# A change to a kernel

A Trainium2 kernel in raw Bass. Each change is traced through the code before it is run; then its result is given, and at the end why.

## The inputs

From the reference program:

~~~python
D_MODEL = 1024
BATCH = 1
SEQ = 256
DEPTH = 1
N_MEM = 256
HEAD_DIM = 64
FOX_HEADS = D_MODEL // HEAD_DIM
FOX_W = FOX_HEADS * HEAD_DIM
SB_HEADS = D_MODEL // HEAD_DIM
SB_W = SB_HEADS * HEAD_DIM
LRU_W = D_MODEL
LRU_BLOCKS = D_MODEL // HEAD_DIM
LRU_BW = LRU_W // LRU_BLOCKS
LRU_CONV = 4
LRU_C = 8.0
MEM_HEADS = 4
MEM_HD = D_MODEL // MEM_HEADS
MEM_W = MEM_HEADS * MEM_HD
N_BRANCH = 4
BRANCH_W = D_MODEL
D_FF = ((8 * D_MODEL // 3 + 255) // 256) * 256
FFN_CONV = 3
Q_BLOCK = 128
EPS = 1e-6
N_IN = 3 * FOX_W + FOX_HEADS + 2 * LRU_W + 3 * SB_W + MEM_W + N_BRANCH * D_MODEL
DEPTH_2 = 2
GRID_W = 64
CTX_LEN = 256
N_HEADS = 8
N_KV_HEADS = 2
HEAD_DIM_2 = 128
Q_PER_KV = N_HEADS // N_KV_HEADS
ROPE_THETA = 10000.0
GLA_HEADS = 4
GLA_DK = D_MODEL // 2 // GLA_HEADS
GLA_DV = D_MODEL // GLA_HEADS
GLA_RANK = 16
GLA_TAU = 16.0
GLA_CHUNK = 64
CONV_CH = D_MODEL
CONV_WIDTH = 31
D_FF_2 = -(-8 * D_MODEL // (3 * 256)) * 256
ALPHA = (2.0 * DEPTH_2) ** 0.25
def setup_inputs(seed=0):
    out = dict(first_inputs(seed))
    for name, value in second_inputs(seed + 1).items():
        if name != "x":
            out[name + "_2"] = value
    return out
def setup_inputs(seed=0):
    import zlib
    import numpy as np
    out = dict(_drawn_inputs(seed))
    spreads = {}
    factors = {'attn_norm_g': 6.676,
     'mem_norm_g': 8.0,
     'fox_q_norm_g': 8.0,
     'fox_k_norm_g': 8.0,
     'lru_conv_b': 5.65,
     'lru_b_a': 8.0,
     'lru_b_x': 8.0,
     'mem_q_norm_g': 8.0,
     'mem_k_norm_g': 8.0,
     'b_gate': 8.0,
     'ffn_norm_g': 4.93,
     'ffn_conv_b': 8.0,
     'ctx_2': 8.0,
     'c_ctx_2': 8.0,
     'b_ada_2': 6.706,
     'q_norm_2': 8.0,
     'k_norm_2': 8.0,
     'w_att_o_2': 7.4,
     'gla_w_a2_2': 8.0,
     'gla_b_a_2': 8.0,
     'gla_norm_2': 8.0,
     'conv_b_dw_2': 8.0,
     'conv_ln_g_2': 8.0,
     'conv_ln_b_2': 8.0}
    for name, (base, spread) in spreads.items():
        noise = np.random.default_rng([zlib.crc32(name.encode()), seed]).standard_normal(out[name].shape)
        drawn = base * np.exp(spread * noise) if base else spread * noise
        out[name] = jnp.asarray(drawn.astype(out[name].dtype))
    for name, factor in factors.items():
        out[name] = (out[name] * factor).astype(out[name].dtype)
    return out
~~~

## The kernel

This version passes the check below. Parts that the changes do not touch are left out, as marked.

~~~python
from contextlib import ExitStack
import numpy as np
import concourse.bass as bass
from concourse import mybir
F32 = mybir.dt.float32
BF16 = mybir.dt.bfloat16
U32 = mybir.dt.uint32
ALU = mybir.AluOpType
ACT = mybir.ActivationFunctionType
AX = mybir.AxisListType.X
P = 128
D = 1024
KC = D // P
S = 256
T2 = 2 * S
CTX = slice(0, S)
XS = slice(S, T2)
# ... lines 18 to 20 left out
EPS = 1e-6
# ... lines 22 to 24 left out
FW = 112
# ... lines 26 to 29 left out
ACT_SET_SIGMOID = 2
ACT_SET_LN_EXP = 6
# ... lines 32 to 35 left out
def first_column(layer):
    return 0 if layer < LAYERS - 1 else S
def norm_column(kind, layer):
    return 0 if kind == "ln_mixer" else first_column(layer)
def phases():
    full = KC * P
    out = [("prepare", 0, 1, []), ("forget", 0, 1, []),
           ("fox_first", 0, 1, [full] * 3), ("fox", 0, 7, [full] * 3), ("fox_last", 0, 1, []),
           ("lru_in", 0, 8, [full, full, 2 * P]),
           ("stick_first", 0, 1, [full] * 3), ("stick", 0, 7, [full] * 3), ("stick_last", 0, 1, []),
           ("memory_first", 0, 1, [full] * 6), ("memory", 0, 3, [full] * 6), ("memory_last", 0, 1, []),
           ("merge1", 0, 8, [full] * 8), ("out1", 0, 2, [full] * 4),
           ("norm_ffn1", 0, 1, []), ("up1", 0, 11, [full] * 4),
           ("down1", 0, 4, [full, full, 6 * P] * 2)]
    for l in range(LAYERS):
        out += [("ln_mixer", l, 1, []),
                ("attend_first", l, 1, [full] * 4), ("attend", l, 1, [full] * 6), ("attend_last", l, 1, [full] * 2),
# ... lines 53 to 55 left out
                ("ln_ffn", l, 1, []), ("up2", l, 11, [full] * 4),
                ("down2", l, 4, [full, full, 6 * P] * 2), ("post_ffn", l, 1, [])]
    return out
def column_layout(names_widths):
    at, out = 0, {}
    for name, width in names_widths:
# ... lines 62 to 75 stand in the diff
          ("strict_big", 3 * P), ("levels", len(LEVELS) * P), ("twice_ident", P), ("cos", S), ("sin", S),
          ("run_f", T2), ("run_b", T2)]
CCOL, N_CONSTS = column_layout(CONSTS)
EARLY_CONSTS = CCOL["mean128"]
# ... lines 80 to 84 left out
    def sem(self, name):
        if name not in self.sems:
            self.sems[name] = self.ctx.enter_context(self.nc.semaphore(name))
        return self.sems[name]
class Step:
    def __init__(self, tally, plan, number, turn):
        self.tally, self.plan, self.number, self.turn = tally, plan, number, turn
        self.made = {}
        self.layer = plan[number][1]
        kind = plan[number][0]
# ... lines 95 to 97 left out
        self.next = 0 if kind.endswith("_first") else turn + 1
# ... lines 99 to 104 left out
    def done(self, name, k=0):
        return self.tally.sem(name), (self.start(name) + (k + 1)) * self.unit(name)
    def before(self, name, k=0):
# ... lines 108 to 110 left out
    def earlier(self, name, k):
        counts = self.tally.counted.get(name, {})
        n = int(name in self.tally.primed) + sum(self.plan[p][2] * n for p, n in counts.items() if p < self.number)
        return self.tally.sem(name), max(1, n - k)
    def so_far(self, name):
        return self.tally.sem(name), self.start(name) + self.made.get(name, 0)
    def tick(self, name):
        self.made[name] = self.made.get(name, 0) + 1
        row = self.tally.seen.setdefault(name, {})
        row[self.number] = row.get(self.number, 0) + 1
        return self.tally.sem(name), self.unit(name)
def program(nc, params, consts, stream, ada, cond, x_in, mem_in, ctx_in, out, counted):
    plan = phases()
    with ExitStack() as ctx:
        tally = Tally(nc, ctx, counted)
        def sb(name, *shape):
            return ctx.enter_context(nc.sbuf_tensor(name, [P, *shape], F32))
        X = sb("X", KC, T2)
        H = sb("H", KC, T2)
        YG = sb("YG", 3 * KC * T2)
        MX = sb("MX", KC, T2)
        SQ = sb("SQ", KC, T2)
        WORK = sb("WORK", 6144)
        PR = sb("PR", N_PARAMS)
        CN = sb("CN", N_CONSTS)
        slots = sb("W", SLOTS, KC, P)
        W = [slots[:, u] for u in range(SLOTS)]
        small = sb("small", 64)
        MODS = [sb(f"MOD{l}", ADA_TILES, 2) for l in range(LAYERS)]
        ada_sums = sb("ada_sums", ADA_MERGE, 2)
        tile_sum = sb("tile_sum", T2)
        lru_c = sb("lru_c", KC)
        bank = [ctx.enter_context(nc.psum_tensor(f"bank{b}", [P, 512], F32)) for b in range(8)]
# ... lines 144 to 148 left out
        def const(name, width=P, rows=P, at=0):
            return CN[0:rows, CCOL[name] + at:CCOL[name] + at + width]
        def par(name, c=0, rows=P):
            return PR[0:rows, bass.ds(PCOL[name] + c, 1)]
        def work(at, *shape):
            n = int(np.prod(shape))
            v = WORK[:, at:at + n]
            if len(shape) == 2:
                v = v.rearrange("p (a b) -> p a b", a=shape[0])
            return v
        def wide(ap, n):
            return ap.broadcast_to([ap.shape[0], ap.shape[1], n])
        ident = const("ident")
# ... lines 162 to 167 left out
        rstd = work(4096, 2, 512)
        vt = work(5120, 4, P)
        kn2 = work(2560, 2, S)
        forget_f = sb("forget_f", S)
        ident_b = ctx.enter_context(nc.sbuf_tensor("ident_b", [P, P], BF16))
        causal_b = ctx.enter_context(nc.sbuf_tensor("causal_b", [P, P], BF16))
# ... lines 174 to 177 left out
        block = ctx.enter_context(nc.Block())
        def run(engine, bodies, prologue=None, ahead=(), heads=None):
# ... lines 180 to 193 stand in the diff
                        body(Step(tally, plan, number, 0))
                    else:
                        with engine.Fori(0, turns) as turn:
                            body(Step(tally, plan, number, turn))
                engine.drain().then_inc(tally.sem("phase_done"), 1)
        def soft_max(dve, s, k, logits, segments):
            dve.wait_ge(*s.done("logits", k))
            for j, (o, w) in enumerate(segments):
                mm = dve.tensor_reduce(rowmax[:, k % 2, j:j + 1], logits[:, o:o + w], AX, ALU.max, negate=True)
            mm.then_inc(*s.tick("rowmax"))
        def soft_exp(act, s, k, logits, segments):
            act.wait_ge(*s.done("rowmax", k))
            act.wait_ge(*s.before(f"transposed{k % 2}", k // 2))
            for j, (o, w) in enumerate(segments):
                e = act.activation(probs[:, k % 2, o:o + w], logits[:, o:o + w], ACT.Exp,
                                   bias=rowmax[:, k % 2, j:j + 1], accum_out=rowsum[:, k % 2, j:j + 1])
# ... lines 210 to 247 left out
        def attend_order(s):
            heads = attend_projections(s)
# ... lines 250 to 325 left out
        up_s = work(0, 2, T2)
        up_c = work(1024, 2, T2)
# ... lines 328 to 337 stand in the diff
                if not n:
                    continue
                s = Step(tally, plan, number, 0)
                for u, w in enumerate(widths):
                    slot = u % SLOTS
                    if last_use[slot]:
                        sp.wait_ge(tally.sem("unit"), last_use[slot])
                    sp.dma_start(W[slot][:, 0:w // P, :], stream[first + u, :, 0:w]
# ... lines 346 to 351 stand in the diff
                if turns > 1:
                    with sp.Fori(1, turns) as turn:
                        for u, w in enumerate(widths):
                            sp.wait_ge(tally.sem("unit"), turn * n + (first - n + u + 1))
                            sp.dma_start(W[u][:, 0:w // P, :], stream[turn * n + (first + u), :, 0:w]
# ... lines 357 to 360 left out
            sp.wait_ge(tally.sem("phase_done"), WORKERS * len(plan))
            sp.dma_start(out, X[:, :, XS]).then_inc(tally.sem("stored"), 16)
            sp.wait_ge(tally.sem("stored"), 16)
        @block.tensor
        def _(pe):
            follows = [("ln_ffn", 0), ("ln_ffn", 1), ("ln_mixer", 1)]
# ... lines 367 to 374 left out
            def project_tokens(s, u, outs, col0, tick=True):
                pe.wait_ge(*s.done(f"loaded{u}"))
                for t, o in enumerate(outs):
                    for c in range(KC):
                        m = pe.matmul(o, H[:, c, col0 + t * P:col0 + (t + 1) * P], W[u][:, c, :],
# ... lines 380 to 383 left out
            def mean_square(s, out_ap, cols, name):
                for c in range(KC):
                    pe.wait_ge(*s.done("squared", c))
# ... lines 387 to 397 stand in the diff
                o = [bank[7][64 * k:64 * k + 64, 0:S] for k in range(2)]
                for k in range(2):
# ... lines 400 to 412 left out
            def fox(s):
# ... lines 414 to 429 left out
                if s.projects:
                    pe.wait_ge(*s.before("rstd"))
# ... lines 432 to 435 left out
                    m.then_inc(*s.tick("variance"))
# ... lines 437 to 441 left out
            def lru_in(s):
# ... lines 443 to 452 left out
            def stick(s):
                if s.attends:
# ... lines 455 to 457 left out
                    rows = [slice(64 * k, 64 * k + 64) for k in range(2)]
# ... lines 459 to 524 left out
            def merge1(s):
# ... lines 526 to 570 left out
                    m = pe.matmul(bank[0][:, 0:T2 - c0], const("mean1024"), tile_sum[:, c0:T2], start=True, stop=True)
# ... lines 572 to 588 left out
            def attend(s):
# ... lines 590 to 592 left out
                for stage, i, part, parts in attend_order(s):
# ... lines 594 to 633 left out
                    elif stage == "logits":
                        g, kind, q = units[i]
# ... lines 636 to 662 left out
            def gla(s):
# ... lines 664 to 753 left out
                m.then_inc(*s.tick("variance"))
            def conv(s):
                cols = slice(first_column(s.layer), T2)
# ... lines 757 to 760 left out
                for b in range(2):
                    pe.wait_ge(*s.before(f"gate{b}"))
                    project(s, 2 + 2 * b, bank[2 + 2 * b][:, 0:n], cols)
                    pe.wait_ge(*s.before(f"mixed{b}"))
                    project(s, 3 + 2 * b, bank[3 + 2 * b][:, 0:n], cols, src=Y2[b])
            run(pe, {"prepare": prepare, "forget": forget, "fox": fox, "lru_in": lru_in,
                     "stick": stick,
                     "memory": memory, "merge1": merge1, "out1": out_tiles, "norm_ffn1": norm_ffn1, "up1": up,
                     "down1": down, "ln_mixer": layernorm, "attend": attend,
# ... lines 770 to 777 stand in the diff
                act.add_instruction(mybir.InstLoadActFuncSet(
                    act_func_set_id=which, name=nc.get_next_instruction_name(),
                    engine=mybir.EngineType.Activation, ins=[], outs=[]))
            def fence(s):
                act.wait_ge(*s.so_far("act"))
            def rsqrt(s, out_ap, mean_ap, tmp, factor=1.0, name="rstd", eps=EPS):
                act.activation(tmp, mean_ap, ACT.Ln, bias=eps).then_inc(*s.tick("act"))
                fence(s)
# ... lines 786 to 793 stand in the diff
                act.activation(y, bank[7][0:FW, 0:S], ACT.Identity, bias=par("bf", 0, FW)).then_inc(*s.tick("act"))
                fence(s)
                act.activation(e, y, ACT.Abs).then_inc(*s.tick("act"))
                fence(s)
# ... lines 798 to 807 stand in the diff
                    act.wait_ge(*s.before("variance"))
                act.activation(sq2[:, j, 0:width], bank[j][:, 0:width], ACT.Square).then_inc(*s.tick("qk_squared"))
            def rstd_pair(s, factors, readers):
                act.wait_ge(*s.done("variance"))
                act.wait_ge(*s.before(readers))
                act.activation(rstd[:, 1, :], bank[3][:, :], ACT.Ln, bias=EPS).then_inc(*s.tick("act"))
                fence(s)
                for j, factor in enumerate(factors):
                    e = act.activation(rstd[:, 0, j * S:(j + 1) * S], rstd[:, 1, j * S:(j + 1) * S], ACT.Exp,
                                       scale=-0.5, bias=float(np.log(factor)))
                e.then_inc(*s.tick("rstd"))
# ... lines 819 to 825 left out
            def fox(s):
# ... lines 827 to 833 left out
                    soft_take(act, s, 0, bank[6], 3 * P)
                    soft_take(act, s, 1, bank[5], 3 * P)
# ... lines 836 to 843 stand in the diff
                act.activation(lru_r[:, bass.ds(i * S, S)], bank[2][:, 0:S], ACT.Sigmoid, bias=par("lru_ba", i))
                act.activation(lru_i[:, bass.ds(i * S, S)], bank[3][:, 0:S], ACT.Sigmoid, bias=par("lru_bx", i))\
# ... lines 846 to 848 left out
                act.activation(lru_t2[:, cs], lru_t2[:, cs], ACT.Tanh, scale=float(np.sqrt(2 / np.pi)))
                act.wait_ge(*s.done("log_a"))
                act.activation(lru_t1[:, cs], lru_r[:, cs], ACT.Tanh)
            def lru_root(s):
                cs = bass.ds(s.next * S, S)
                act.wait_ge(*s.done("one_minus_a2"))
                act.activation(lru_u, lru_u, ACT.Ln).then_inc(*s.tick("act"))
                fence(s)
                act.activation(lru_u, lru_u, ACT.Exp, scale=0.5)
                act.activation(lru_r[:, cs], lru_r[:, cs], ACT.Exp).then_inc(*s.tick("root"))
            def stick(s):
                if s.attends:
                    for k in range(2):
# ... lines 862 to 866 left out
                        act.activation(e, bank[4 + k][:, 0:3 * P], ACT.Abs).then_inc(*s.tick("log_beta"))
                        act.wait_ge(*s.so_far("log_beta"))
                        act.activation(e, e, ACT.Exp, scale=-1.0).then_inc(*s.tick("act"))
                        fence(s)
                        act.activation(e, e, ACT.Ln, bias=1.0).then_inc(*s.tick("log1p"))
# ... lines 872 to 900 left out
            def merge(s, count, width, bias):
                for n in range(count):
                    act.wait_ge(*s.done("unit", 2 * n))
                    act.wait_ge(*s.before(f"mixed{n}"))
                    act.activation(sg[:, n, 0:width], bank[2 * n][:, 0:width], ACT.Sigmoid,
                                   bias=bias(n)).then_inc(*s.tick(f"gate{n}"))
            def merge1(s):
                merge(s, 4, S, lambda n: par("b_gate", s.turn + n * KC))
            def norm_ffn1(s):
                for c in range(KC):
                    act.activation(SQ[:, c, XS], X[:, c, XS], ACT.Square).then_inc(*s.tick("squared"))
                act.wait_ge(*s.done("variance"))
                rsqrt(s, work(0, S), bank[0][:, 0:S], work(512, S))
            def up1(s):
# ... lines 915 to 917 left out
            def up2(s):
                n = T2 - first_column(s.layer)
                for j in range(2):
# ... lines 921 to 927 stand in the diff
                c0 = norm_column(s.plan[s.number][0], s.layer)
                n = T2 - c0
                conv = s.plan[s.number][0] == "conv_norm"
                cen = Y2[2] if conv else H
                for c in range(KC):
                    act.wait_ge(*s.done("centred", c))
                    act.activation(SQ[:, c, c0:T2], cen[:, c, c0:T2], ACT.Square).then_inc(*s.tick("squared"))
                act.wait_ge(*s.done("variance"))
                rsqrt(s, work(0, n), bank[1][:, 0:n], work(512, n))
                if conv:
                    tables(ACT_SET_SIGMOID)
                for c in range(KC):
                    act.wait_ge(*s.done("scaled", c))
                    for part in ([0, 1] if c0 == 0 else [1]):
                        cs = slice(part * S, (part + 1) * S)
                        act.activation(dest[:, c, cs], cen[:, c, cs], ACT.Identity, scale=scale(c, part),
                                       bias=shift(c, part)).then_inc(*s.tick("affine"))
                    if conv:
                        act.wait_ge(*s.so_far("affine"))
                        act.activation(SQ[:, c, c0:T2], cen[:, c, c0:T2], ACT.Sigmoid).then_inc(*s.tick("conv_sig"))
# ... lines 948 to 963 left out
            def attend(s):
                heads, units = attend_projections(s), attend_units(s.layer)
                normed = [f for f, head in enumerate(heads) if head != "v"]
                for stage, i, part, parts in attend_order(s):
                    if stage == "project" and part == parts - 1:
# ... lines 969 to 972 left out
                        else:
                            n = T2 if heads[i] == "k" else T2 - first_column(s.layer)
                            act.wait_ge(*s.before("variance", normed.index(i)))
                            act.activation(sq2[:, 0, 0:n], attend_bank(s, i)[:, 0:n], ACT.Square)\
                               .then_inc(*s.tick("head_squared"))
                    elif stage == "variance":
                        n = T2 if heads[i] == "k" else T2 - first_column(s.layer)
                        act.wait_ge(*s.done("variance", normed.index(i)))
# ... lines 981 to 990 left out
            def gla(s):
# ... lines 992 to 1000 left out
                for func, scale, bias in ((ACT.Abs, 1.0, 0.0), (ACT.Exp, -1.0, 0.0), (ACT.Ln, 1.0, 1.0)):
                    fence(s)
                    for d in range(2):
                        e = (gtmp, gtmp2)[d]
                        act.activation(e, dist[:, d, :] if func == ACT.Abs else e, func, scale=scale, bias=bias)\
                           .then_inc(*s.tick("gate_ln" if func == ACT.Ln else "act"))
                act.wait_ge(*s.done("unit", 2))
                act.activation(gq[:, c0:T2], bank[0][:, 0:n], ACT.Copy, scale=P ** -0.5).then_inc(*s.tick("q_taken"))
# ... lines 1009 to 1022 left out
                act.activation(kw[:, :, :], kw[:, :, :], ACT.Exp, scale=1 / GLA_TAU).then_inc(*s.tick("kw_exp"))
# ... lines 1024 to 1045 left out
                for u in range(2):
                    act.wait_ge(*s.done("unit", 5 + u))
                    act.activation(gr[:, u, 0:n], bank[6 + u][:, 0:n], ACT.Exp, scale=-1.0).then_inc(*s.tick("r_exp"))
                act.wait_ge(*s.done("gla_out"))
                for e in range(2):
                    act.activation(dist[:, e, 0:n], bank[6 + e][:, 0:n], ACT.Square).then_inc(*s.tick("gla_squared"))
                act.wait_ge(*s.done("variance"))
                rsqrt(s, eq[:, 0:n], bank[0][:, 0:n], ek[:, 0:n], 1.0, "gla_rstd")
            def conv(s):
                n = T2 - first_column(s.layer)
                act.wait_ge(*s.done("unit", 1))
                act.wait_ge(*s.before("glu"))
                act.activation(conv_sg[:, 0:n], bank[1][:, 0:n], ACT.Sigmoid).then_inc(*s.tick("glu_sig"))
                for b in range(2):
                    act.wait_ge(*s.done("unit", 2 + 2 * b))
                    act.wait_ge(*s.before(f"mixed{b}"))
                    act.activation(sg2[:, b, 0:n], bank[2 + 2 * b][:, 0:n], ACT.Sigmoid).then_inc(*s.tick(f"gate{b}"))
            bodies = {"prepare": prepare, "forget": forget, "fox": fox, "lru_in": lru_in,
                      "stick": stick, "memory": memory, "merge1": merge1, "norm_ffn1": norm_ffn1, "up1": up1,
                      "ln_mixer": ln_mixer, "attend": attend, "gla": gla,
                      "conv": conv, "conv_norm": conv_norm, "post_mixer": post_mixer, "ln_ffn": ln_ffn,
                      "up2": up2, "post_ffn": post_ffn}
            sets = {"prepare": ACT_SET_LN_EXP, "lru_in": ACT_SET_SIGMOID, "stick_first": ACT_SET_LN_EXP,
                    "merge1": ACT_SET_SIGMOID,
# ... lines 1070 to 1109 stand in the diff
                link(s, dve.reciprocal(t, t))
                link(s, dve.tensor_tensor(t, t, e, ALU.mult))
                link(s, dve.tensor_tensor(w, t, t, ALU.mult))
                link(s, dve.tensor_scalar(q, w, 2.0 / 19, 2.0 / 17, ALU.mult, ALU.add))
                for n in range(15, 0, -2):
                    link(s, dve.tensor_tensor(q, q, w, ALU.mult))
                    link(s, dve.tensor_scalar(q, q, 2.0 / n, None, ALU.add))
                link(s, dve.tensor_tensor(q, q, t, ALU.mult))
                lam = PR[:, PCOL["lru_lam"]:PCOL["lru_lam"] + KC]
# ... lines 1119 to 1126 stand in the diff
                r = slice(64 * k, 64 * k + 64)
                dve.tensor_copy(y[r, s.now, :], bank[7][r, 0:S]).then_inc(*s.tick(f"taken_out{k}"))
            def fox(s):
# ... lines 1130 to 1134 left out
                if s.projects:
# ... lines 1136 to 1141 left out
                    dve.wait_ge(*s.done("rstd"))
                    for k, rows in enumerate((slice(0, 64), slice(64, P))):
                        o = dve.scalar_tensor_tensor(qn2[rows, k, :], bank[0][rows, 0:S], PR[rows, PCOL["fox_qg"]:PCOL["fox_qg"] + 1],
                                                     rstd[rows, 0, 0:S], ALU.mult, ALU.mult)
                    o.then_inc(*s.tick("q_taken"))
                    for k, rows in enumerate((slice(0, 64), slice(64, P))):
                        o = dve.scalar_tensor_tensor(kn2[rows, k, :], bank[1][rows, 0:S], PR[rows, PCOL["fox_kg"]:PCOL["fox_kg"] + 1],
                                                     rstd[rows, 0, S:T2], ALU.mult, ALU.mult)
# ... lines 1150 to 1153 left out
            def lru_in(s):
# ... lines 1155 to 1157 left out
                link(s, dve.tensor_scalar(xc, bank[0][:, 0:S], par("lru_w", i + 3 * KC), par("lru_b", i),
                                          ALU.mult, ALU.add))
# ... lines 1160 to 1162 left out
                    o = dve.scalar_tensor_tensor(part, bank[0][:, 0:S - sh], par("lru_w", i + tap * KC), part,
                                                 ALU.mult, ALU.add)
# ... lines 1165 to 1192 left out
            def stick(s):
                if s.projects:
                    lru_square(s)
                if s.attends:
                    for k in range(2):
# ... lines 1198 to 1200 left out
                        dve.tensor_tensor(e, e, const("strict", 3 * P), ALU.mult).then_inc(*s.tick("softplus"))
# ... lines 1202 to 1218 left out
            def memory(s):
# ... lines 1220 to 1225 left out
                if s.projects:
                    dve.wait_ge(*s.done("rstd"))
                    for u in range(2):
                        o = dve.scalar_tensor_tensor(kn[:, u * S:(u + 1) * S], bank[0][:, u * S:(u + 1) * S],
                                                     par("mem_kg", u), rstd[:, 0, 0:S], ALU.mult, ALU.mult)
                    o.then_inc(*s.tick("k_taken"))
                    for u in range(2):
# ... lines 1233 to 1239 stand in the diff
                u = k % ADA_SLOTS
                dve.wait_ge(tally.sem("ada_done"), n + (k + 1))
# ... lines 1242 to 1251 left out
            def merge(s, count, cols):
                w = T2 - cols.start
                for n in range(count):
                    dve.wait_ge(*s.done("unit", 2 * n + 1))
                    dve.wait_ge(*s.done(f"gate{n}"))
                    dest = MX[:, s.turn, cols]
# ... lines 1258 to 1260 left out
                    else:
                        link(s, dve.tensor_tensor(sg[:, n, 0:w], sg[:, n, 0:w], bank[2 * n + 1][:, 0:w], ALU.mult))
                        dve.tensor_tensor(dest, dest, sg[:, n, 0:w], ALU.add).then_inc(*s.tick(f"mixed{n}"))
# ... lines 1264 to 1267 left out
            def merge1(s):
                merge(s, 4, XS)
            def merge2(s):
                c0 = first_column(s.layer)
                for j in range(2):
# ... lines 1273 to 1276 left out
                    dve.tensor_tensor(MX[:, tile, c0:T2], MX[:, tile, c0:T2], g, ALU.add)\
                       .then_inc(*s.tick(f"mixed{j}"))
            def out1(s):
                for u in range(4):
# ... lines 1281 to 1287 stand in the diff
                ada_keep(n, 1, n - ADA_TILES, 2, 8 + 11 + 1)
            def down1(s):
                n = s.turn * ADA_DOWN + (ADA_TILES + ADA_UP * 11 + 2)
                for j in range(2):
                    dve.wait_ge(*s.done("unit", 3 * j + 2))
                    t = X[:, s.turn * 2 + j, XS]
                    dve.tensor_tensor(t, t, bank[j][:, 0:S], ALU.add).then_inc(*s.tick(f"added{j}"))
# ... lines 1295 to 1319 left out
            def norm_ffn1(s):
                dve.wait_ge(*s.done("rstd"))
# ... lines 1322 to 1324 left out
            def up1(s):
                for j in range(2):
# ... lines 1327 to 1334 left out
                    dve.scalar_tensor_tensor(c[:, 2:S], g[:, 0:S - 2], par("ffn_w", f), c[:, 2:S],
                                             ALU.mult, ALU.add).then_inc(*s.tick(f"gate_conv{j}"))
# ... lines 1337 to 1343 left out
            def up2(s):
# ... lines 1345 to 1361 left out
            def layernorm(s):
                c0 = norm_column(s.plan[s.number][0], s.layer)
                n = T2 - c0
                kind = s.plan[s.number][0]
                src, cen = (Y2[2], Y2[2]) if kind == "conv_norm" else (X, H)
# ... lines 1367 to 1383 left out
            def attend(s):
                c0 = first_column(s.layer)
                cos, sin = const("cos", S), const("sin", S)
                heads, units = attend_projections(s), attend_units(s.layer)
                normed = [f for f, head in enumerate(heads) if head != "v"]
                for stage, i, part, parts in attend_order(s):
                    if stage in ("variance", "rotate"):
                        n = T2 if heads[i] == "k" else T2 - c0
                        dest = att_ks[s.next % 2] if heads[i] == "k" else att_q[:, heads[i], c0:T2]
                    if stage == "variance":
                        gain = par(f"kg{s.layer}" if heads[i] == "k" else f"qg{s.layer}")
# ... lines 1395 to 1413 left out
                    elif stage == "values":
                        g, kind, q = units[i]
# ... lines 1416 to 1515 left out
            def conv(s):
# ... lines 1517 to 1527 left out
                for tap in range(CONV):
                    src, w = padded[:, parts, tap:tap + S], par(f"conv_w{s.layer}", s.turn + tap * KC)
# ... lines 1530 to 1541 left out
                link(s, dve.tensor_tensor(total, total, sums[0], ALU.add))
                for b in range(2):
                    dve.wait_ge(*s.done("unit", 3 + 2 * b))
                    dve.wait_ge(*s.done(f"gate{b}"))
                    dest, gates = MX[:, s.turn, c0:T2], sg2[:, b, 0:n]
                    if b == 0:
                        dve.tensor_tensor(dest, gates, bank[3][:, 0:n], ALU.mult).then_inc(*s.tick("mixed0"))
                        dve.wait_ge(*s.done("mixed0"))
                    else:
                        link(s, dve.tensor_tensor(gates, gates, bank[5][:, 0:n], ALU.mult))
                        dve.tensor_tensor(dest, dest, gates, ALU.add).then_inc(*s.tick("mixed1"))
            run(dve, {"prepare": prepare, "forget": forget, "fox": fox, "lru_in": lru_in,
                      "stick": stick, "memory": memory, "merge1": merge1, "out1": out1, "norm_ffn1": norm_ffn1,
                      "up1": up1, "down1": down1, "ln_mixer": layernorm,
# ... lines 1556 to 1562 stand in the diff
                pool.nop().then_inc(tally.sem(name), 1)
            number = {kind: n for n, (kind, layer, _, _) in reversed(list(enumerate(plan)))}
            pool.wait_ge(tally.sem("phase_done"), WORKERS * number["memory_first"])
            pool.dma_start(MX[:, :, CTX], cond).then_inc(tally.sem("cond_loaded"), 16)
            pool.wait_ge(tally.sem("phase_done"), WORKERS * number["merge1"])
# ... lines 1568 to 1575 left out
def unit(w, col, width=P):
    rows = w.shape[0]
# ... lines 1578 to 1633 left out
def parameters(a):
# ... lines 1635 to 1639 left out
    wf = np.zeros((P, KC, FW), np.float32)
    bf = np.zeros((FW, 1), np.float32)
# ... lines 1642 to 1646 left out
    put("fox_qg", np.tile(a["fox_q_norm_g"][0], 2)[:, None])
    put("fox_kg", np.tile(a["fox_k_norm_g"][0], 2)[:, None])
# ... lines 1649 to 1701 left out
    rows = np.arange(P)[:, None] % 64
# ... lines 1703 to 1709 left out
def kernel(**inputs):
# ... lines 1711 to 1718 left out
    def build(counted):
        nc = bacc.Bacc("TRN2", target_bir_lowering=False, num_devices=1)
        ins = {k: nc.dram_tensor(k, v.shape, F32, kind="ExternalInput").ap() for k, v in arrays.items()}
# ... lines 1722 to 1729 left out
~~~

## The check

Each version is built for the chip and then run in the instruction-level simulator with its race detector on. The run must end, and the outputs must be finite and agree with the reference within bounds. A version can fail by a data race, a semaphore race, a deadlock, NaN or inf, wrong values, a read of memory that it has not written, or a refusal by the build. The simulator fills memory that was never written with NaN and refuses most reads of bytes that still belong to an earlier tile.

## Change 1, to the kernel above

~~~diff
--- before.py
+++ after.py
@@ -62,14 +62,16 @@
         out[name] = at
         at += width
     return out, at
-PARAMS = [("attn_g", KC), ("mem_g", KC), ("wf", KC * FW), ("bf", 1), ("fox_qg", 1), ("fox_kg", 1),
-          ("lru_w", 4 * KC), ("lru_b", KC), ("lru_ba", KC), ("lru_bx", KC), ("lru_lam", KC),
+PARAMS = [("lru_lam", KC), ("attn_g", KC), ("wf", KC * FW), ("bf", 1), ("fox_qg", 1), ("fox_kg", 1),
+          ("mem_g", KC),
+          ("lru_w", 4 * KC), ("lru_b", KC), ("lru_ba", KC), ("lru_bx", KC),
           ("mem_qg", 2), ("mem_kg", 2), ("b_gate", 4 * KC), ("ffn_g", KC), ("ffn_w", 3 * FT), ("ffn_b", FT)]
 for _l in range(LAYERS):
     PARAMS += [(f"b_ada{_l}", 48), (f"qg{_l}", 1), (f"kg{_l}", 1), (f"wglr{_l}", KC * 48), (f"gla_ba{_l}", 8),
                (f"gla_g{_l}", 2), (f"conv_w{_l}", CONV * KC), (f"conv_b{_l}", KC), (f"conv_g{_l}", KC),
                (f"conv_be{_l}", KC), (f"ln1_g{_l}", KC), (f"ln1_b{_l}", KC), (f"ln2_g{_l}", KC), (f"ln2_b{_l}", KC)]
 PCOL, N_PARAMS = column_layout(PARAMS)
+EARLY_PARAMS = PCOL["mem_g"]
 CONSTS = [("ident", P), ("mean1024", P), ("mean64", P), ("causal_neg", P), ("head_mul", 16), ("head_add", 16),
           ("keys_mul", 1), ("keys_add", 1),
           ("mean128", P), ("mean256", P), ("ones", P), ("suffix", P), ("swap", P), ("strict", 3 * P),
@@ -180,14 +182,14 @@
             for number, (kind, layer, turns, _) in enumerate(plan):
                 if number and (kind, layer) not in ahead:
                     engine.wait_ge(tally.sem("phase_done"), WORKERS * number)
-                if kind == "stick_first":
-                    engine.wait_ge(tally.sem("late_inputs"), 32)
+                if kind == "lru_in":
+                    engine.wait_ge(tally.sem("late_inputs"), 48)
                 if kind == "stick":
                     engine.wait_ge(tally.sem("strict_cast"), 1)
                 if prologue is not None:
                     prologue(kind)
                 if heads is not None and kind in heads:
-                    heads[kind]()
+                    heads[kind](layer)
                 body = bodies.get(kind.removesuffix("_first").removesuffix("_last"))
                 if body is not None:
                     if turns == 1:
@@ -328,10 +330,12 @@
         small_f = work(0, 2, S)
         @block.sync
         def _(sp):
-            sp.dma_start(X[:, :, XS], x_in).then_inc(tally.sem("inputs"), 16)
-            sp.dma_start(MX[:, :, CTX], mem_in).then_inc(tally.sem("inputs"), 16)
-            sp.dma_start(CN[:, 0:EARLY_CONSTS], consts[:, 0:EARLY_CONSTS]).then_inc(tally.sem("inputs"), 16)
-            sp.dma_start(PR[:, :], params).then_inc(tally.sem("inputs"), 16)
+            lam = slice(PCOL["lru_lam"], PCOL["lru_lam"] + KC)
+            sp.dma_start(PR[:, lam], params[:, lam]).then_inc(tally.sem("lam_loaded"), 16)
+            for h in range(2):
+                sp.dma_start(X[:, 4 * h:4 * h + 4, XS], x_in[:, 4 * h:4 * h + 4, :]).then_inc(tally.sem(f"x_loaded{h}"), 16)
+            sp.dma_start(CN[:, 0:EARLY_CONSTS], consts[:, 0:EARLY_CONSTS]).then_inc(tally.sem("consts_loaded"), 16)
+            sp.dma_start(PR[:, KC:EARLY_PARAMS], params[:, KC:EARLY_PARAMS]).then_inc(tally.sem("params_loaded"), 16)
             first, last_use = 0, [0] * SLOTS
             for number, (kind, layer, turns, widths) in enumerate(plan):
                 n = len(widths)
@@ -346,6 +350,9 @@
                                  .rearrange("p (c m) -> p c m", m=P)).then_inc(*s.tick(f"loaded{slot}"))
                     last_use[slot] = first + u + 1
                 if kind == "fox":
+                    sp.dma_start(MX[:, :, CTX], mem_in).then_inc(tally.sem("mem_loaded"), 16)
+                    sp.dma_start(PR[:, EARLY_PARAMS:N_PARAMS], params[:, EARLY_PARAMS:N_PARAMS])\
+                      .then_inc(tally.sem("late_inputs"), 16)
                     sp.dma_start(X[:, :, CTX], ctx_in).then_inc(tally.sem("late_inputs"), 16)
                     sp.dma_start(CN[:, EARLY_CONSTS:N_CONSTS], consts[:, EARLY_CONSTS:N_CONSTS])\
                       .then_inc(tally.sem("late_inputs"), 16)
@@ -387,11 +394,18 @@
                     m = pe.matmul(out_ap, const("mean1024"), SQ[:, c, cols], start=c == 0, stop=c == KC - 1)
                 m.then_inc(*s.tick(name))
             def prepare(s):
-                pe.wait_ge(tally.sem("inputs"), 64)
-                mean_square(s, bank[0][:, :], slice(0, T2), "variance")
+                pe.wait_ge(tally.sem("consts_loaded"), 16)
+                mean_square(s, bank[0][:, 0:S], XS, "variance")
+                pe.wait_ge(tally.sem("params_loaded"), 16)
+            def mem_variance(layer):
+                pe.wait_ge(tally.sem("mem_squared"), KC)
+                for c in range(KC):
+                    m = pe.matmul(bank[3][:, 0:S], const("mean1024"), SQ[:, c, CTX], start=c == 0, stop=c == KC - 1)
+                m.then_inc(tally.sem("mem_variance"), 1)
             def forget(s):
                 wf = PR[:, PCOL["wf"]:PCOL["wf"] + KC * FW].rearrange("p (c m) -> p c m", c=KC)
                 for c in range(KC):
+                    pe.wait_ge(*s.earlier("attn_normed", KC - 1 - c))
                     m = pe.matmul(bank[7][0:FW, 0:S], wf[:, c, :], H[:, c, XS], start=c == 0, stop=c == KC - 1)
                 m.then_inc(*s.tick("forget_logits"))
             def pv_pair(s, values, weights):
@@ -770,8 +784,8 @@
                      "gla": gla, "conv": conv, "conv_norm": layernorm, "merge2": merge2,
                      "out2": out_tiles,
                      "post_mixer": layernorm, "ln_ffn": layernorm, "up2": up, "down2": down, "post_ffn": layernorm},
-                ahead=[("fox_first", 0), ("up1", 0), ("attend_first", 0), ("attend_first", 1), ("up2", 0), ("up2", 1)]
-                + follows)
+                ahead=[("forget", 0), ("fox_first", 0), ("up1", 0), ("attend_first", 0), ("attend_first", 1), ("up2", 0), ("up2", 1)]
+                + follows, heads={"fox_last": mem_variance})
         @block.scalar
         def _(act):
             def tables(which):
@@ -786,8 +800,24 @@
                 act.activation(out_ap, tmp, ACT.Exp, scale=-0.5, bias=float(np.log(factor)))\
                    .then_inc(*s.tick(name))
             def prepare(s):
+                act.wait_ge(tally.sem("lam_loaded"), 16)
+                lam = PR[:, PCOL["lru_lam"]:PCOL["lru_lam"] + KC]
+                act.activation(small[:, 0:KC], lam, ACT.Abs).then_inc(*s.tick("act"))
+                fence(s)
+                act.activation(small[:, 0:KC], small[:, 0:KC], ACT.Exp, scale=-1.0).then_inc(*s.tick("lam_exp"))
+                for c in range(KC):
+                    act.wait_ge(tally.sem(f"x_loaded{c // 4}"), 16)
+                    act.activation(SQ[:, c, XS], X[:, c, XS], ACT.Square).then_inc(*s.tick("squared"))
                 act.wait_ge(*s.done("variance"))
-                rsqrt(s, work(1024, T2), bank[0][:, :], work(1536, T2))
+                rsqrt(s, work(1024, S), bank[0][:, 0:S], work(1536, S))
+            def square_mem(c):
+                act.wait_ge(tally.sem("mem_loaded"), 16)
+                act.activation(SQ[:, c, CTX], MX[:, c, CTX], ACT.Square).then_inc(tally.sem("mem_squared"), 1)
+            def mem_rstd(layer):
+                act.wait_ge(tally.sem("mem_variance"), 1)
+                act.activation(tile_sum[:, CTX], bank[3][:, 0:S], ACT.Ln, bias=EPS).then_inc(tally.sem("mem_rstd"), 1)
+                act.wait_ge(tally.sem("mem_rstd"), 1)
+                act.activation(tile_sum[:, CTX], tile_sum[:, CTX], ACT.Exp, scale=-0.5).then_inc(tally.sem("mem_rstd"), 1)
             def forget(s):
                 act.wait_ge(*s.done("forget_logits"))
                 y, e = small_f[0:FW, 0, :], small_f[0:FW, 1, :]
@@ -798,10 +828,6 @@
                 act.activation(e, e, ACT.Exp, scale=-1.0).then_inc(*s.tick("act"))
                 fence(s)
                 act.activation(e, e, ACT.Ln, bias=1.0).then_inc(*s.tick("forget_ln"))
-                lam = PR[:, PCOL["lru_lam"]:PCOL["lru_lam"] + KC]
-                act.activation(small[:, 0:KC], lam, ACT.Abs).then_inc(*s.tick("act"))
-                fence(s)
-                act.activation(small[:, 0:KC], small[:, 0:KC], ACT.Exp, scale=-1.0).then_inc(*s.tick("lam_exp"))
             def square_pair(s, j, unit_event, width):
                 act.wait_ge(*s.done("unit", unit_event))
                 if j == 0:
@@ -836,8 +862,10 @@
                 if s.projects:
                     rstd_pair(s, (64 ** -0.5, 1.0), "k_taken")
                     take_values(s)
+                    square_mem(s.next)
             def lru_in(s):
                 i = s.turn
+                act.wait_ge(tally.sem("mem_normed"), 1)
                 act.wait_ge(*s.done("unit", 1))
                 act.activation(lru_g[:, bass.ds(i * S, S)], bank[1][:, 0:S], ACT.Copy).then_inc(*s.tick("gate_taken"))
                 act.wait_ge(*s.done("unit", 2))
@@ -921,7 +949,7 @@
                     act.wait_ge(*s.done("unit", 2 * j))
                     act.wait_ge(*s.before(f"hidden{j}"))
                     act.activation(up_s[:, j, 0:n], bank[2 * j][:, 0:n], ACT.Sigmoid).then_inc(*s.tick(f"gate_sig{j}"))
-            def condition():
+            def condition(layer):
                 act.wait_ge(tally.sem("cond_loaded"), 16)
                 act.activation(cond_sig, MX[:, :, CTX], ACT.Sigmoid).then_inc(tally.sem("cond_sig"), 1)
             def layernorm(s, dest, scale, shift):
@@ -1070,40 +1098,17 @@
                     "norm_ffn1": ACT_SET_LN_EXP, "up1": ACT_SET_SIGMOID, "ln_mixer": ACT_SET_LN_EXP,
                     "conv": ACT_SET_SIGMOID, "conv_norm": ACT_SET_LN_EXP, "post_mixer": ACT_SET_LN_EXP,
                     "up2": ACT_SET_SIGMOID, "post_ffn": ACT_SET_LN_EXP}
-            run(act, bodies, lambda kind: tables(sets[kind]) if kind in sets else None, heads={"merge1": condition})
+            run(act, bodies, lambda kind: tables(sets[kind]) if kind in sets else None, heads={"fox_last": mem_rstd, "merge1": condition})
         @block.vector
         def _(dve):
             def link(s, instruction):
                 instruction.then_inc(*s.tick("dve"))
                 dve.wait_ge(*s.so_far("dve"))
-            def rms_apply(s, dest, src, gain, r):
-                for c in range(KC):
-                    dve.scalar_tensor_tensor(dest[:, c, :], src[:, c, :], par(gain, c), r, ALU.mult, ALU.mult)
             def prepare(s):
-                dve.memset(tile_sum[:, :], 0.0)
-                dve.wait_ge(tally.sem("inputs"), 64)
-                for c in range(KC):
-                    dve.tensor_tensor(SQ[:, c, CTX], MX[:, c, CTX], MX[:, c, CTX], ALU.mult)
-                    dve.tensor_tensor(SQ[:, c, XS], X[:, c, XS], X[:, c, XS], ALU.mult).then_inc(*s.tick("squared"))
-                dve.wait_ge(*s.done("rstd"))
-                rms_apply(s, H[:, :, XS], X[:, :, XS], "attn_g", work(1024, T2)[:, XS])
-            def forget(s):
-                rms_apply(s, H[:, :, CTX], MX[:, :, CTX], "mem_g", work(1024, T2)[:, CTX])
-                y, e = small_f[0:FW, 0, :], small_f[0:FW, 1, :]
-                dve.tensor_copy(ident_b[:, :], ident)
-                dve.tensor_copy(causal_b[:, :], const("causal_neg"))
                 dve.memset(qn2[64:P, 0, :], 0.0)
                 dve.memset(qn2[0:64, 1, :], 0.0)
                 dve.memset(kn2[64:P, 0, :], 0.0)
                 dve.memset(kn2[0:64, 1, :], 0.0)
-                dve.wait_ge(*s.done("forget_ln"))
-                link(s, dve.scalar_tensor_tensor(e, y, 0.0, e, ALU.min, ALU.subtract))
-                link(s, dve.memset(y, 1.0))
-                link(s, dve.tensor_tensor_scan(forget_f[0:FW, :], y, e, 0.0, ALU.mult, ALU.add))
-                for k, rows in enumerate((slice(64, FW), slice(0, FW - 64))):
-                    o = dve.tensor_scalar(kn2[rows, k, :], forget_f[rows, :], CN[rows, CCOL["keys_mul"]:CCOL["keys_mul"] + 1],
-                                          CN[rows, CCOL["keys_add"]:CCOL["keys_add"] + 1], ALU.mult, ALU.add)
-                link(s, o)
                 dve.wait_ge(*s.done("lam_exp"))
                 e, t, w, q = (small[:, j * KC:(j + 1) * KC] for j in range(4))
                 link(s, dve.tensor_scalar(t, e, 2.0, None, ALU.add))
@@ -1119,8 +1124,33 @@
                 link(s, dve.tensor_scalar(t, lam, -1.0, 0.0, ALU.mult, ALU.max))
                 link(s, dve.tensor_tensor(q, q, t, ALU.add))
                 dve.tensor_scalar(lru_c[:, :], q, -8.0, None, ALU.mult)
-            def cast_strict():
-                dve.wait_ge(tally.sem("late_inputs"), 32)
+                dve.wait_ge(tally.sem("consts_loaded"), 16)
+                dve.tensor_copy(ident_b[:, :], ident)
+                dve.tensor_copy(causal_b[:, :], const("causal_neg"))
+                dve.wait_ge(tally.sem("params_loaded"), 16)
+                dve.wait_ge(*s.done("rstd"))
+                for c in range(KC):
+                    dve.scalar_tensor_tensor(H[:, c, XS], X[:, c, XS], par("attn_g", c), work(1024, S), ALU.mult, ALU.mult)\
+                       .then_inc(*s.tick("attn_normed"))
+            def norm_mem(layer):
+                dve.wait_ge(tally.sem("mem_rstd"), 2)
+                for c in range(KC):
+                    o = dve.scalar_tensor_tensor(H[:, c, CTX], MX[:, c, CTX], par("mem_g", c), tile_sum[:, CTX],
+                                                 ALU.mult, ALU.mult)
+                o.then_inc(tally.sem("mem_normed"), 1)
+                dve.wait_ge(tally.sem("mem_normed"), 1)
+                dve.memset(tile_sum[:, :], 0.0)
+            def forget(s):
+                y, e = small_f[0:FW, 0, :], small_f[0:FW, 1, :]
+                dve.wait_ge(*s.done("forget_ln"))
+                link(s, dve.scalar_tensor_tensor(e, y, 0.0, e, ALU.min, ALU.subtract))
+                link(s, dve.memset(y, 1.0))
+                link(s, dve.tensor_tensor_scan(forget_f[0:FW, :], y, e, 0.0, ALU.mult, ALU.add))
+                for k, rows in enumerate((slice(64, FW), slice(0, FW - 64))):
+                    o = dve.tensor_scalar(kn2[rows, k, :], forget_f[rows, :], CN[rows, CCOL["keys_mul"]:CCOL["keys_mul"] + 1],
+                                          CN[rows, CCOL["keys_add"]:CCOL["keys_add"] + 1], ALU.mult, ALU.add)
+                link(s, o)
+            def cast_strict(layer):
                 dve.tensor_copy(strict_b[:, :], const("strict_big", 3 * P)).then_inc(tally.sem("strict_cast"), 1)
             def take_pair(s, k, y):
                 dve.wait_ge(*s.done(f"pv{k}"))
@@ -1233,7 +1263,7 @@
                         o = dve.scalar_tensor_tensor(qn[:, u * S:(u + 1) * S], bank[1][:, u * S:(u + 1) * S],
                                                      par("mem_qg", u), rstd[:, 0, S:T2], ALU.mult, ALU.mult)
                     o.then_inc(*s.tick("q_taken"))
-            def condition():
+            def condition(layer):
                 dve.wait_ge(tally.sem("cond_sig"), 1)
                 dve.tensor_tensor(MX[:, :, CTX], MX[:, :, CTX], cond_sig, ALU.mult).then_inc(tally.sem("ada_done"), 1)
             def ada_tile(n, k):
@@ -1281,7 +1311,7 @@
                     dve.wait_ge(*s.done("unit", u))
                     t = X[:, s.turn * 4 + u, XS]
                     dve.tensor_tensor(t, t, bank[u][:, 0:S], ALU.add).then_inc(*s.tick(f"added{u}"))
-            def ada_before_down1():
+            def ada_before_down1(layer):
                 n = ADA_TILES + ADA_UP * 11
                 for k in range(2):
                     ada_tile(n, k)
@@ -1556,7 +1586,7 @@
                       "attend": attend, "gla": gla, "conv": conv, "conv_norm": layernorm, "merge2": merge2,
                       "out2": out2, "post_mixer": layernorm, "ln_ffn": layernorm, "up2": up2, "down2": down2,
                       "post_ffn": layernorm},
-                heads={"stick_first": cast_strict, "merge1": condition, "down1": ada_before_down1})
+                heads={"lru_in": norm_mem, "stick_first": cast_strict, "merge1": condition, "down1": ada_before_down1})
         @block.gpsimd
         def _(pool):
             for name in sorted(tally.primed):
~~~

### Trace

1. The hunks, in the diff's order.
- PARAMS: `lru_lam` moves to columns 0..7, `mem_g` moves behind `fox_kg`, and `EARLY_PARAMS = PCOL["mem_g"]` is new.
- `run`: the `late_inputs` wait moves from `stick_first` at 32 to `lru_in` at 48, and heads take a layer.
- sync: `inputs` splits into `lam_loaded`, `x_loaded0/1`, `consts_loaded` and `params_loaded`. The loads of MX CTX and the late PR columns move to `fox`.
- PE: `prepare` covers XS only, `mem_variance` uses bank 3 at the head of `fox_last`, `forget` waits on `attn_normed`, and `("forget", 0)` joins `ahead`.
- ACT: the lam exp and the squares move into `prepare`; `square_mem` and `mem_rstd` (in `tile_sum` CTX) are new; `lru_in` waits on `mem_normed`.
- DVE: the lam polynomial, casts and qn2/kn2 memsets move to `prepare`; `norm_mem` runs at the head of `lru_in`.

2. Parameters. `lru_lam` is at 0..7 and the second load is `KC:EARLY_PARAMS`, so it starts at 8 where `attn_g` starts. The third load is `EARLY_PARAMS:N_PARAMS`. The three tile the tensor without overlap. Printed readers before `lru_in` use lam, attn_g, wf, bf, fox_qg and fox_kg, all early. DVE reads lam after `lam_exp`, which ACT ticks after its `lam_loaded` wait. ACT reads `par("bf")` after `forget_logits`, and PE had waited on `params_loaded` 16. These reads are ordered.

3. Late inputs. Three DMAs of 16 give 48, and 48 needs all of them. `lru_in` comes before `stick_first`, and DVE passes the `run` wait before `norm_mem`. Removing the wait in `cast_strict` therefore loses nothing.

4. Can ACT hang in `fox_first` on `mem_loaded`? In the `fox` entry, sync first waits `unit` at the last uses of slots 0..2, values 1, 2 and 3 from `fox_first`. ACT's `square_mem(0)` comes after `rstd_pair` and `take_values`, and the three projections do not need it. Sync then loads three tiles and issues the MX DMA before the `Fori(1, turns)` loop. No cycle appears.

5. Squares. `s.next` is 0 in `fox_first`, then turn + 1: 1 on the first `fox` trip, 4 on the middle trip, 7 on the last. All eight columns are made, `mem_squared` reaches 8, and PE waits for `KC` = 8. PE enters `fox_last` through the phase wait, so ACT has finished the earlier bank 3 `rstd_pair` reads. ACT reads bank 3 after `mem_variance` 1. Uses of bank 3 in the unseen body of `fox_last` cannot be checked.

6. `tile_sum`. ACT writes Ln, increments `mem_rstd` to 1, waits for 1, and writes Exp to reach 2. DVE waits for 2, reads eight times, waits `mem_normed` 1, then zeroes the whole tile. The printed accumulation use, `tile_sum[:, c0:T2]`, is after `merge1`. The memset's new place is sound on the printed lines. Ln, Exp, Abs and Square all run before the sigmoid load of `lru_in`.

7. First normalization. ACT squares columns 0..3 after `x_loaded0` and 4..7 after `x_loaded1`. PE waits `squared` 1..8 and writes bank 0. DVE waits `rstd` and ticks `attn_normed` eight times. In `forget`, `earlier("attn_normed", KC - 1 - c)` has n = 8: c = 0 waits for 1, c = 4 for 5, c = 7 for 8. H is complete for PE, which also covers the following `fox_first`. Reuse of bank 0 there is ordered through `rstd`.

8. kn2 occupies WORK 2560..3071; rsqrt uses 1024..1279 and 1536..1791; `small_f` uses 0..511. The memsets of kn2 do not meet those. The definition of qn2 is left out.

9. Does skipping the phase wait for `forget` preserve the counter? Every engine ends a phase with `engine.drain().then_inc(tally.sem("phase_done"), 1)`, and entry needs `WORKERS * number`. PE, ACT and DVE are the engines that call `run` in the printed code, so WORKERS is taken as 3 and entering `forget` needs 3. Call the `prepare` increments P0, A0 and D0. Before, PE could not enter `forget` before 3, so only those three could meet the wait.

10. Now PE gives P0, skips the wait, runs eight matmuls and gives P1. Its requirements for P1 are `consts_loaded`, `params_loaded`, `squared` and `attn_normed` 8. None is D0 or A0: `attn_normed` is attached to DVE's last `scalar_tensor_tensor`, while D0 belongs to the drain behind it. A0 likewise sits on ACT's drain, behind its `rstd` tick. So P1 is unordered with D0 and A0.

11. For ACT's wait of 3, A0 and P0 are two, and the third can be D0 or P1. For DVE's wait, D0 and P0 are two, and the third can be A0 or P1. The probable timing is D0 first, since PE still has the c = 7 matmul after `attn_normed` 8; nothing enforces it. The Trainium skill's DMA page shows the same arithmetic for a shared semaphore, where a later operation's increments fill an earlier one's count.

12. Do the existing `ahead` phases share this? `fox_first` on PE needs `qk_squared` for its variance, which ACT makes inside `fox_first` after its own wait for 6. The PE end increment therefore follows all six intended ones and cannot replace any. The printed layernorm form likewise takes `squared` from ACT in the phase itself. `forget` on PE needs nothing from ACT or DVE inside `forget`, which makes it different.

13. Is data hurt as well? After `attn_normed` 8, DVE has only its drain left, and after `rstd`, ACT has only its drain left. ACT's `forget` touches bank 7, ordered by `forget_logits`, and WORK 0..511. DVE's `forget` reads behind `forget_ln`. No printed wrong bytes follow, so values would probably be right.

14. Weighing. The input splits, the memory normalization and the `tile_sum` reuse close on the printed lines. What remains is `phase_done` ≥ 3 at `forget`, which P1 can meet in place of D0 or A0. It is structural on every schedule, though it shows only if the detector judges by order and not by observed arrival. The forecast is a semaphore race there, with a pass as the main alternative.

Verdict before the run: it fails with a semaphore race (chance of passing: 39 in 100).

### Result

The version failed with a semaphore race.

~~~text
SemaphoreRace: PE (I-1381) increments semaphore 116:phase_done from 3 to 4 and is not ordered after Activation (I-4948)'s wait for it >= 3, which can be met by DVE (I-6829) (incremented it to 3) and also by this update: on hardware the wait may pass after either.
~~~

## Trying a fix

Steps 9 to 11 found this: the message's 3 to 4 is P1, unordered with ACT's wait for 3, which D0 should meet. PE needs the intended three increments before its `forget` drain. Waiting behind the matmuls also covers DVE's wait and keeps the early start.

~~~diff
--- before.py
+++ after.py
@@ -409,4 +409,5 @@
                     m = pe.matmul(bank[7][0:FW, 0:S], wf[:, c, :], H[:, c, XS], start=c == 0, stop=c == KC - 1)
                 m.then_inc(*s.tick("forget_logits"))
+                pe.wait_ge(tally.sem("phase_done"), WORKERS * s.number)
             def pv_pair(s, values, weights):
                 o = [bank[7][64 * k:64 * k + 64, 0:S] for k in range(2)]
~~~

`s.number` is 1, so PE waits for 3 and P1 follows P0, A0 and D0. The `forget` increments of ACT and DVE already follow their own waits for 3. No cycle arises: A0 and D0 need nothing from PE's `forget`, and `forget_logits` is ticked first. The later `fox_first` increment keeps its `qk_squared` ordering. The remaining risk is a hidden fault in left-out uses of bank 3, SQ or MX. Chance of passing: 83 in 100.

The patched version passed the check.

The pass confirms that with PE's wait for 3 behind the `forget` matmuls the detector reports no race in the whole program; the patched version was not run on a chip. The patch cures the fault by adding real order: P1 now follows P0, A0 and D0. The early matmuls stay. What it gives up is PE's start on the `fox_first` projections before A0 and D0.

## Why change 1 failed

For a wait for at least a count, an increment outside that count is safe when it is ordered after the wait, or after the increments that the wait counted. The message reports that P1 is not ordered after ACT's wait and can meet it in place of D0, so the first kind of order is missing; step 10 shows that the second is missing too. Before the change PE's own phase wait at `forget` gave the second kind of order.

On the printed lines an early pass skips only drains: ACT and DVE work is gated by `forget_logits` and `forget_ln`, so wrong data on a chip is not shown (not run).

The trace in hindsight. The forecast was right, and steps 9 to 11 decided it. The message settles step 11's guess of arrival order, since DVE made the value 3 and PE then 4, and step 14's doubt, since the detector judged by order and not by arrival. Step 9 took `WORKERS` as 3 from the printed calls of `run`, its definition being left out; the message's `>= 3` agrees. Step 12 rested on left-out PE lines for `qk_squared`; the patched version keeps `("fox_first", 0)` ahead and passes, which agrees. Step 13's harmless data was not tested alone. Steps 5 and 8 leave bank 3 in `fox_last` and qn2 unseen; the patched version keeps both and passes.

To carry over. When an engine is allowed to skip a wait on a counter shared by all engines, check that each increment it makes before it next waits on that counter is ordered after the other engines' waits that it could help to meet, or after the increments those waits count; otherwise that increment can meet a wait meant for theirs. The skipped wait can be moved behind the early work, to just before the increment.
